# A change to a kernel

A Trainium2 kernel in Tile. Each change is traced through the code before it is run; then its result is given, and at the end why.

## The inputs

From the reference program:

~~~python
D_MODEL = 1024
BATCH = 1
SEQ = 1024
DEPTH = 2
HEAD_DIM = 64
FOURIER_WIDTH = D_MODEL // 4
FOURIER_CH = HEAD_DIM
N_FOURIER_GROUPS = FOURIER_WIDTH // FOURIER_CH
ATTN_WIDTH = D_MODEL // 2
N_Q_HEADS = ATTN_WIDTH // HEAD_DIM
N_KV_HEADS = 2
KV_WIDTH = N_KV_HEADS * HEAD_DIM
MEM_WIDTH = D_MODEL // 4
N_MEM_HEADS = MEM_WIDTH // HEAD_DIM
N_MEM = 256
MIX_WIDTH = FOURIER_WIDTH + ATTN_WIDTH + MEM_WIDTH
IN_WIDTH = FOURIER_WIDTH + ATTN_WIDTH + 2 * KV_WIDTH + MEM_WIDTH
WINDOW = 128
BLOCK = 128
ROPE_THETA = 10000.0
D_FF = -(-8 * D_MODEL // (3 * 256)) * 256
EPS = 1e-6
NEG_INF = -1e30
kernel_name = 'hybrid_fourier_window_memory_encoder'
_drawn_inputs = setup_inputs
def setup_inputs(seed: int = 0) -> dict:
    key = jax.random.key(seed)
    ks = jax.random.split(key, 20)
    f32 = jnp.float32
    def nrm(k, shape, scale):
        return jax.random.normal(k, shape, f32) * scale
    def gain(k, shape):
        return 1.0 + 0.05 * jax.random.normal(k, shape, f32)
    x = jax.random.normal(ks[0], (BATCH, SEQ, D_MODEL), f32)
    mem = jax.random.normal(ks[1], (BATCH, N_MEM, D_MODEL), f32)
    positions = jnp.broadcast_to(jnp.arange(SEQ, dtype=jnp.int32)[None, :], (BATCH, SEQ))
    return {
        'x': x,
        'mem': mem,
        'positions': positions,
        'g_pre_mix': gain(ks[2], (DEPTH, D_MODEL)),
        'w_in': nrm(ks[3], (DEPTH, D_MODEL, IN_WIDTH), D_MODEL ** -0.5),
        'w_fourier': nrm(ks[4], (DEPTH, N_FOURIER_GROUPS, FOURIER_CH, FOURIER_CH), FOURIER_CH ** -0.5),
        'sink': nrm(ks[5], (DEPTH, N_Q_HEADS), 0.5),
        'g_mem': gain(ks[6], (DEPTH, D_MODEL)),
        'w_mem_kv': nrm(ks[7], (DEPTH, D_MODEL, 2 * MEM_WIDTH), D_MODEL ** -0.5),
        'g_grp': gain(ks[8], (DEPTH, MIX_WIDTH)),
        'w_out': nrm(ks[9], (DEPTH, MIX_WIDTH, D_MODEL), MIX_WIDTH ** -0.5),
        'g_post_mix': gain(ks[10], (DEPTH, D_MODEL)),
        'g_pre_ffn': gain(ks[11], (DEPTH, D_MODEL)),
        'w_ffn_in': nrm(ks[12], (DEPTH, D_MODEL, 2 * D_FF), D_MODEL ** -0.5),
        'w_ffn_out': nrm(ks[13], (DEPTH, D_FF, D_MODEL), D_FF ** -0.5),
        'g_post_ffn': gain(ks[14], (DEPTH, D_MODEL)),
    }
def setup_inputs(seed=0):
    import zlib
    import numpy as np
    out = dict(_drawn_inputs(seed))
    spreads = {}
    factors = {'sink': 8.0}
    for name, (base, spread) in spreads.items():
        noise = np.random.default_rng([zlib.crc32(name.encode()), seed]).standard_normal(out[name].shape)
        drawn = base * np.exp(spread * noise) if base else spread * noise
        out[name] = __import__('jax').numpy.asarray(drawn.astype(out[name].dtype))
    for name, factor in factors.items():
        out[name] = (out[name] * factor).astype(out[name].dtype)
    return out
~~~

## The kernel

This version passes the check below. Parts that the changes do not touch are left out, as marked.

~~~python
import math
from contextlib import ExitStack
import numpy as np
import concourse.bass as bass
import concourse.tile as tile
from concourse import mybir
from concourse._compat import with_exitstack
from concourse.masks import make_identity
F32 = mybir.dt.float32
F32R = mybir.dt.float32r
I32 = mybir.dt.int32
AF = mybir.ActivationFunctionType
ALU = mybir.AluOpType
AX = mybir.AxisListType
P = 128
D = 1024
S = 1024
NT = S // P
NK = D // P
DEPTH = 2
HD = 64
FW = 256
# ... lines 23 to 25 left out
NMEM = 256
IN_W = FW + AW + 2 * KVW + MW
DFF = 2816
NFF = DFF // P
EPS = 1e-6
NEG = -1e30
# ... lines 32 to 39 stand in the diff
    parts = []
    top = math.floor(math.log2(value))
    low = top + 1
    rest = value
    for w in widths:
        low -= w
        part = math.floor(rest / 2.0 ** low) * 2.0 ** low
        parts.append(part)
        rest -= part
    return parts, rest
def weave(*streams):
    order = []
    for si, units in enumerate(streams):
        order += [((i + 0.5) / len(units), si, i, u) for i, u in enumerate(units)]
    for *_, u in sorted(order, key=lambda o: o[:3]):
        u()
@with_exitstack
def tile_encoder(ctx: ExitStack, tc: tile.TileContext, T, C, out):
    nc = tc.nc
# ... lines 59 to 65 stand in the diff
        for tag, n in PS_BUFS.items()
    }
    drp = ctx.enter_context(tc.tile_pool(name="drp", bufs=1, space=bass.MemoryType.DRAM))
    uid = [0]
    def nm(s):
        uid[0] += 1
        return f"{s}_{uid[0]}"
    def s8(shape, dt=F32R, name="s"):
# ... lines 74 to 81 stand in the diff
        return psp[tag].tile([P] + list(shape), F32, tag=tag, name=nm(name))
    f32 = lambda ap: ap.bitcast(F32)
    mm = nc.tensor.matmul
    def split(hi, lo, src, lo_eng=None):
        nc.scalar.copy(hi, src)
        (lo_eng or nc.vector).tensor_tensor(out=lo, in0=src, in1=f32(hi), op=ALU.subtract)
    class Acc:
        def __init__(self, dst, n):
            self.dst, self.n, self.i = dst, 3 * n, 0
        def add(self, ah, al, bh, bl):
# ... lines 92 to 94 left out
    ident = cp.tile([P, P], F32, name="ident")
# ... lines 96 to 100 left out
    halfpi = cp.tile([P, 1], F32, name="halfpi")
    nc.vector.memset(halfpi, math.pi / 2)
    mask = cp.tile([P, 3 * P], F32, name="mask")
# ... lines 104 to 109 left out
        out=mask[:, 2 * P : 3 * P], in_=mask[:, 2 * P : 3 * P], pattern=[[-1, P]],
        compare_op=ALU.is_ge, fill=NEG, base=0, channel_multiplier=1,
    )
# ... lines 113 to 119 stand in the diff
        nc.gpsimd.tensor_scalar(out=v, in0=ss, scalar1=1.0 / n, scalar2=EPS, op0=ALU.mult, op1=ALU.add)
        r = sm(width, name)
        nc.gpsimd.tensor_tensor(out=r, in0=v, in1=mhalf[:, 0:width], op=ALU.pow)
        return r
    def gain(row, name):
        g = s4([D], name=name)
# ... lines 126 to 151 stand in the diff
        )
        BIG = 1.5 * 2.0 ** 23
        two_pi = 2 * math.pi
# ... lines 155 to 161 stand in the diff
        def less(dst, n, part, src):
            nc.vector.scalar_tensor_tensor(out=dst, in0=n, scalar=-part, in1=src, op0=ALU.mult, op1=ALU.add)
# ... lines 164 to 170 stand in the diff
        less(ang, n1, p_parts[3], ang)
        less(ang, n2, q_parts[1], ang)
        less(ang, n1, p_parts[4], ang)
        less(ang, n1, p_parts[5], ang)
        less(ang, n2, q_parts[2], ang)
# ... lines 176 to 218 stand in the diff
        pt = ps([512], "zT", tag)
        acc = Acc(pt, NK)
        sl = slice(ci * P, (ci + 1) * P)
        for k in range(NK):
            acc.add(w[k][0][:, sl], w[k][1][:, sl], hsl(hT, half, 0, k), hsl(hT, half, 1, k))
        return pt
    def wmov(w, hT, t, pt):
        half, c = divmod(t, 4)
        sl = slice(c * P, (c + 1) * P)
# ... lines 228 to 242 left out
    class Memory:
# ... lines 244 to 246 left out
        def units(self):
            return [lambda: self.norm(0), lambda: self.norm(1), lambda: self.keys(0), lambda: self.keys(1),
                    lambda: self.values(0), lambda: self.values(1)]
        def norm(self, mt):
# ... lines 251 to 256 left out
            ss = sm(1, "ss")
# ... lines 258 to 260 left out
            for kg in range(2):
# ... lines 262 to 265 left out
                sl = slice(mt * P, mt * P + P)
                split(self.mT[0][kg][:, :, sl], self.mT[1][kg][:, :, sl], pt)
        def m(self, hl, k, sl=slice(0, NMEM)):
# ... lines 269 to 279 left out
        def values(self, mt):
# ... lines 281 to 285 left out
            sl = slice(mt * P, mt * P + P)
# ... lines 287 to 289 left out
    class Mix:
# ... lines 291 to 293 left out
        def fourier_tables(self):
            AB = s4([2, 2, 2, 2, HD], F32R, name="AB")
            nc.vector.memset(f32(AB), 0.0)
            cc = t2([2, P], name="chan")
            nc.sync.dma_start(cc, C["chan"].rearrange("s p c -> p s c"))
            for pr in range(2):
                wf = t2([HD], name="wf")
                nc.sync.dma_start(wf, T["w_fourier"][self.l, 2 * pr : 2 * pr + 2].rearrange("g c e -> (g c) e"))
                for s in range(2):
                    pt = ps([HD], "abp", "pT")
                    mm(pt, cc[:, s, :], wf, start=True, stop=True)
                    for j in range(2):
                        r = slice(64 * j, 64 * j + 64)
                        split(AB[r, pr, 0, s, j, :], AB[r, pr, 1, s, j, :], pt[r])
            self.AB = AB
            self.PQ = {}
        def zf_load(self):
            self.wzf = load_w(self.win, 0, 256, nc.gpsimd)
        def zf(self, half):
# ... lines 313 to 319 stand in the diff
                PQ = s4([2, 2, 2, P], name="PQ")
                self.PQ[half, cp2] = PQ
                for ci in range(2):
                    pq = ps([2, 2, P], "pq", "pT")
                    c = cp2 * 2 + ci
                    sl = slice(c * P, c * P + P)
                    for pr in range(2):
                        acc = Acc(pq[:, pr].rearrange("p a b -> p (a b)"), 1)
                        ab = [self.AB[:, pr, i].rearrange("p a b c -> p (a b c)") for i in range(2)]
                        acc.add(zs[pr][0][:, sl], zs[pr][1][:, sl], ab[0], ab[1])
                    nc.scalar.copy(PQ[:, ci].rearrange("p q r c -> p r q c"), pq)
        def fourier_units(self):
# ... lines 332 to 334 left out
            st = {}
            def even():
                V = {key: t.rearrange("p t q r c -> p t q (r c)") for key, t in self.PQ.items()}
                new = lambda name: s4([2, 2, 256], name=name)
                A = [new("fa") for _ in range(2)]
                st["B"] = B = [new("fb") for _ in range(2)]
                for i in range(2):
                    TT(A[i], V[0, i], V[1, i], ALU.add)
                    TT(B[i], V[0, i], V[1, i], ALU.subtract)
                st["E"] = E = [new("fe") for _ in range(2)]
                TT(E[0], A[0], A[1], ALU.add)
# ... lines 346 to 355 stand in the diff
                for i in range(2):
                    acc.add(th[:, i], tl[:, i], dh[:, i], dl[:, i])
                y = t2([256], name="yfs")
                ss = sm(1, "yfss")
                nc.scalar.activation(y, pt, AF.Square, accum_out=ss)
                rs = rsqrt_mean(ss, FW, 1)
                nc.scalar.activation(y, pt, AF.Copy, scale=rs[:, 0:1])
                pT = ps([2, P], "yfT", "pT")
                for i in range(2):
                    nc.tensor.transpose(pT[:, i, :], y[:, i * P : (i + 1) * P], ident)
                for half in range(2):
                    nc.scalar.copy(
                        self.yf[half].rearrange("p k (c r) -> p k c r", r=8)[:, :, :, r],
                        pT[:, :, half * 64 : half * 64 + 64],
# ... lines 370 to 376 stand in the diff
                    TT(d, E[0][:, 0], E[0][:, 1], ALU.subtract)
                elif r == 2:
                    TT(d[:, 0], E[1][:, 0, 0], E[1][:, 1, 1], ALU.subtract)
                    TT(d[:, 1], E[1][:, 0, 1], E[1][:, 1, 0], ALU.add)
                else:
                    TT(d[:, 0], E[1][:, 0, 0], E[1][:, 1, 1], ALU.add)
                    TT(d[:, 1], E[1][:, 0, 1], E[1][:, 1, 0], ALU.subtract)
                finish(r, d)
            def odd():
                B = st["B"]
                st["O"] = O = [s4([2, 2, 256], name="fo") for _ in range(2)]
                TT(O[0][:, 0, 0], B[0][:, 0, 0], B[1][:, 0, 1], ALU.subtract)
                TT(O[0][:, 0, 1], B[0][:, 0, 1], B[1][:, 0, 0], ALU.add)
                TT(O[1][:, 0, 0], B[0][:, 0, 0], B[1][:, 0, 1], ALU.add)
                TT(O[1][:, 0, 1], B[0][:, 0, 1], B[1][:, 0, 0], ALU.subtract)
                g = t2([2, 256], name="fg")
                h = t2([2, 256], name="fh")
                TT(g, B[0][:, 1], B[1][:, 1], ALU.subtract)
                TT(h, B[0][:, 1], B[1][:, 1], ALU.add)
                TT(O[0][:, 1, 0], g[:, 0], h[:, 1], ALU.subtract)
                TT(O[0][:, 1, 1], h[:, 0], g[:, 1], ALU.add)
                TT(O[1][:, 1, 0], h[:, 0], g[:, 1], ALU.subtract)
                TT(O[1][:, 1, 1], g[:, 0], h[:, 1], ALU.add)
# ... lines 400 to 406 stand in the diff
                    s = R if r == 3 else -R
                    STT(d[:, 0], O[1][:, 1, 1], -s, O[1][:, 0, 0])
                    STT(d[:, 1], O[1][:, 1, 0], s, O[1][:, 0, 1])
                finish(r, d)
            return ([even] + [lambda r=r: e_out(r) for r in (0, 4, 2, 6)] + [odd]
                    + [lambda r=r: o_out(r) for r in (1, 5, 3, 7)])
        def rope(self, src, n, t):
# ... lines 414 to 436 stand in the diff
            nc.tensor.transpose(self.kt[:, c, :], kr.rearrange("p h d -> p (h d)"), ident)
            if c == 3:
                ktf = self.kt.rearrange("p c t -> p (c t)")
                sl = slice(half * 512, half * 512 + 512)
                for g in range(2):
                    dup_stack(self.kst[g][0][:, sl], self.kst[g][1][:, sl], ktf, g)
        def q_load(self, g):
            self.wq = load_w(self.win, FW + g * 256, 256, nc.gpsimd)
            self.qst = self.qst if g else {}
        def q(self, g, t):
            half, c = divmod(t, 4)
            pt = ps([256], "qp")
            wmov(self.wq, self.hT, t, pt)
            qr = self.rope(pt, 4, t).rearrange("p h d -> p (h d)")
            qt = ps([2, P], "qT")
            for pr in range(2):
                nc.tensor.transpose(qt[:, pr, :], qr[:, pr * P : pr * P + P], ident)
            if c == 0:
                self.qst[g, half] = [s4([2, 512], F32R, name="qst") for _ in range(2)]
            for j in range(2):
                q_stack(self.qst[g, half][j][:, :, c * P : c * P + P], qt, j)
        def att_scores(self, g, n):
            k0, k1 = max(0, n - 1), min(NT, n + 2)
# ... lines 460 to 466 stand in the diff
                lhs = self.qst[g, half][h % 2][:, h // 2, c * P : c * P + P]
                for i in range(2):
                    mm(pt, lhs, self.kst[g][i][:, k0 * P : k1 * P], start=i == 0, stop=i == 1)
                nc.vector.tensor_tensor_reduce(
                    out=es_[h // 2][:, h % 2, :W], in0=pt, in1=mask[:, m0 : m0 + W], op0=ALU.add, op1=ALU.max,
                    scale=1.0, scalar=-3e38, accum_out=rmax[:, h : h + 1],
                )
            hs = slice(4 * g, 4 * g + 4)
            nmx = sm(4, "nmx")
# ... lines 476 to 481 left out
            den = sm(4, "den")
# ... lines 483 to 488 left out
            rden = sm(4, "rden")
            nc.vector.reciprocal(rden, den)
            for h in range(4):
                eh = es_[h // 2][:, h % 2, :W]
                nc.gpsimd.tensor_scalar(
                    out=eh, in0=eh, scalar1=rden[:, h : h + 1], scalar2=1.0, op0=ALU.mult, op1=ALU.mult
                )
            return es_
        def att_values(self, g, n, es_, dst):
            k0, k1 = max(0, n - 1), min(NT, n + 2)
            nk = k1 - k0
            av = ps([512], "av", "av")
            for j in range(nk):
                pT = ps([4, P], "pT", "pT")
# ... lines 503 to 536 stand in the diff
        def zm(self, half):
            for pr in range(2):
                pt = wstat(self.wzm, pr, self.hT, half)
                self.zst[half, pr] = s4([2, 512], F32R, name="zst")
# ... lines 541 to 547 stand in the diff
            for b in range(2):
                pt = ps([2, NMEM], "ms", "sc")
                for j in range(2):
                    c = 2 * b + j
                    lhs = self.zst[half, h // 2][:, h % 2, c * P : c * P + P]
                    for i in range(2):
                        mm(pt[:, j], lhs, self.mem.km[h // 2][:, h % 2, i], start=i == 0, stop=i == 1)
                bs = slice(2 * b, 2 * b + 2)
                nc.vector.tensor_reduce(out=rmax[:, bs], in_=pt, axis=AX.X, op=ALU.max)
                nc.vector.tensor_scalar_mul(nmx[:, bs], rmax[:, bs], -QK_SCALE)
# ... lines 558 to 570 stand in the diff
            av = ps([512], "mav", "av")
# ... lines 572 to 617 stand in the diff
            w = 2 * len(parts)
            sq = t2([w, P], name="sq")
            for i, p_ in enumerate(parts):
                nc.scalar.activation(sq[:, 2 * i : 2 * i + 2], p_, AF.Square)
            while w > 1:
                w //= 2
                nc.gpsimd.tensor_tensor(out=sq[:, 0:w], in0=sq[:, 0:w], in1=sq[:, w : 2 * w], op=ALU.add)
# ... lines 625 to 631 left out
        def split_y(self, parts):
            hi, lo = t2([4, P], F32R, name="yh"), t2([4, P], F32R, name="yl")
            for i, p_ in enumerate(parts):
                split(hi[:, 2 * i : 2 * i + 2], lo[:, 2 * i : 2 * i + 2], p_)
            return hi, lo
        def fm(self, t, pmd):
            half, c = divmod(t, 4)
            sl = slice(c * P, c * P + P)
# ... lines 640 to 648 stand in the diff
                    for i in range(2):
                        j = 2 * (1 - gi) + i
# ... lines 651 to 672 stand in the diff
                ns = slice(n * 512, n * 512 + 512)
                pt = ps([512], "mo")
                acc = Acc(pt, 4)
                for i in range(4):
                    w = self.woa[2 + i]
                    acc.add(hi[:, i], lo[:, i], w[0][:, ns], w[1][:, ns])
# ... lines 679 to 690 stand in the diff
        sl = slice(half * 512, half * 512 + 512)
        split(act[0][:, sl], act[1][:, sl], sg)
    def load_ffn_in(l, ff):
# ... lines 694 to 703 stand in the diff
            facc[t] = s4([D], name="facc")
        for n in range(2):
            ns = slice(n * 512, n * 512 + 512)
            pt = ps([512], "fo")
            acc = Acc(pt, CH)
            for a, w in zip(acts, ws):
                sl = slice(t * P, t * P + P)
                acc.add(a[0][:, sl], a[1][:, sl], w[0][:, ns], w[1][:, ns])
            dst = facc[t][:, ns]
            if i == 0:
# ... lines 714 to 720 stand in the diff
    x2d = drp.tile([NT, P, D], F32, name="x2d")
# ... lines 722 to 749 stand in the diff
            qs(1, 0) + qs(1, 1) + [mix.fm_load] + [lambda t=t: mix.fm(t, pmd[t]) for t in range(NT)] + [mix.out_load],
# ... lines 751 to 766 stand in the diff
            if t == 0:
                st["gpf"] = gain(T["g_post_ffn"][l], "gpf")
                if l + 1 < DEPTH:
# ... lines 770 to 809 stand in the diff
    n = np.arange(P, dtype=np.float64)[:, None, None]
    r = np.arange(8, dtype=np.float64)[None, :, None]
    k = np.arange(P, dtype=np.float64)[None, None, :]
    ph = 2 * np.pi * np.mod(n * (8 * k + r), S) / S
    dft = np.stack([np.cos(ph), -np.sin(ph)]).astype(np.float32)
    c = np.arange(HD, dtype=np.float64)
    ph = 2 * np.pi * np.mod(np.outer(c, c), HD) / HD
    chan = np.zeros((2, P, P))
    norm = 1.0 / math.sqrt(S * HD)
# ... lines 819 to 822 left out
    invf = np.exp(step.astype(np.float64)).astype(np.float32)
    return {"dft": dft, "chan": chan.astype(np.float32), "invf": invf}
def kernel(**inputs):
# ... lines 826 to 828 left out
    arrays, T, C = {}, {}, {}
    for name in _INS:
        a = np.ascontiguousarray(inputs[name])
        arrays[f"in_{name}"] = a
        T[name] = nc.dram_tensor(f"in_{name}", a.shape, mybir.dt.from_np(a.dtype), kind="ExternalInput").ap()
    for name, a in _constants().items():
        arrays[f"c_{name}"] = a
        C[name] = nc.dram_tensor(f"c_{name}", a.shape, mybir.dt.from_np(a.dtype), kind="ExternalInput").ap()
# ... lines 837 to 841 left out
~~~

## The check

Each version is built for the chip and then run in the instruction-level simulator with its race detector on. The run must end, and the outputs must be finite and agree with the reference within bounds. A version can fail by a data race, a semaphore race, a deadlock, NaN or inf, wrong values, a read of memory that it has not written, or a refusal by the build. The simulator fills memory that was never written with NaN and refuses most reads of bytes that still belong to an earlier tile. Tile gives a tile its slot at its first write; tiles of one tag take their slots in the order in which the code first writes them, while other ready work may be reordered; a deadlock over slots is found when the kernel is built.

## Change 1, to the kernel above

~~~diff
--- before.py
+++ after.py
@@ -32,8 +32,9 @@
 QK_SCALE = HD ** -0.5
 CH = 2
 NCHUNK = NFF // CH
-N_S4 = 31
-N_T2 = 6
+N_S4 = 25
+N_E = 4
+N_T2 = {"tc": 4, "td": 4, "raw": 3}
 N_SM = 24
 PS_BUFS = {"sc": 2, "pT": 2, "av": 1, "pd": 3}
 def _bits_split(value, widths):
@@ -59,7 +60,9 @@
     cp = ctx.enter_context(tc.tile_pool(name="cp", bufs=1))
     hp = ctx.enter_context(tc.tile_pool(name="hp", bufs=8))
     s4p = ctx.enter_context(tc.tile_pool(name="s4p", bufs=N_S4))
-    t2p = ctx.enter_context(tc.tile_pool(name="t2p", bufs=N_T2))
+    ep1 = ctx.enter_context(tc.tile_pool(name="ep1", bufs=2))
+    ep = ctx.enter_context(tc.tile_pool(name="ep", bufs=N_E))
+    t2p = {tag: ctx.enter_context(tc.tile_pool(name=tag + "p", bufs=n)) for tag, n in N_T2.items()}
     smp = ctx.enter_context(tc.tile_pool(name="smp", bufs=N_SM))
     psp = {
         tag: ctx.enter_context(tc.tile_pool(name="ps_" + tag, bufs=n, space=bass.MemoryType.PSUM))
@@ -74,8 +77,8 @@
         return hp.tile([P] + list(shape), dt, tag="s8", name=nm(name))
     def s4(shape, dt=F32, name="q"):
         return s4p.tile([P] + list(shape), dt, tag="s4", name=nm(name))
-    def t2(shape, dt=F32, name="t"):
-        return t2p.tile([P] + list(shape), dt, tag="t2", name=nm(name))
+    def t2(shape, dt=F32, name="t", tag="td"):
+        return t2p[tag].tile([P] + list(shape), dt, tag=tag, name=nm(name))
     def sm(n, name="v"):
         return smp.tile([P, n], F32, tag="sm", name=nm(name))
     def ps(shape, name="ps", tag="pd"):
@@ -113,7 +116,7 @@
     ggT = cp.tile([P, DEPTH * NK], F32, name="ggT")
     nsink = cp.tile([P, DEPTH, 8], F32, name="nsink")
     psink = cp.tile([P, DEPTH, 8], F32, name="psink")
-    CC = cp.tile([P, NT, HD], F32, name="CC")
+    CC = cp.tile([P, NT, HD // 2], F32, name="CC")
     SS = cp.tile([P, NT, HD], F32, name="SS")
     def rsqrt_mean(ss, n, width, name="rs"):
         v = sm(width, name + "v")
@@ -126,26 +129,26 @@
         nc.sync.dma_start(g, row.partition_broadcast(P))
         return g
     def prep():
-        gg = t2([P], name="gg")
+        gg = s4([P], name="gg")
         nc.sync.dma_start(gg[: DEPTH * NK, :], T["g_grp"].rearrange("l (k p) -> (l k) p", p=P))
         pt = ps([DEPTH * NK], "ggp")
         nc.tensor.transpose(pt, gg[: DEPTH * NK, :], ident[: DEPTH * NK, : DEPTH * NK])
         nc.scalar.copy(ggT, pt)
         nc.sync.dma_start(psink, T["sink"].rearrange("l h -> (l h)").partition_broadcast(P).rearrange("p (l h) -> p l h", l=DEPTH))
         nc.vector.tensor_scalar_mul(nsink, psink, -1.0)
-        pi = t2p.tile([NT, P], I32, tag="t2", name=nm("pi"))
+        pi = s4p.tile([NT, P], I32, tag="s4", name=nm("pi"))
         nc.sync.dma_start(pi, T["positions"].rearrange("o (t p) -> (o t) p", p=P))
-        pf = t2p.tile([NT, P], F32, tag="t2", name=nm("pf"))
+        pf = s4p.tile([NT, P], F32, tag="s4", name=nm("pf"))
         nc.vector.tensor_copy(pf, pi)
         pp_ = ps([NT], "posT")
         nc.tensor.transpose(pp_, pf, ident[:NT, :NT])
         pos = sm(NT, "pos")
         nc.vector.tensor_copy(pos, pp_)
-        invf = t2([HD // 2], name="invf")
+        invf = s4([HD // 2], name="invf")
         nc.sync.dma_start(invf, C["invf"].partition_broadcast(P))
         H = HD // 2
         shp = [NT, H]
-        ang = t2(shp, name="ang")
+        ang = s4(shp, name="ang")
         nc.vector.tensor_tensor(
             out=ang, in0=pos[:, :, None].to_broadcast([P, NT, H]),
             in1=invf[:, None, :].to_broadcast([P, NT, H]), op=ALU.mult,
@@ -155,7 +158,7 @@
         p_parts, p_rest = _bits_split(two_pi * 4096, [7] * 6)
         q_parts, q_rest = _bits_split(two_pi, [12] * 3)
         def count(src, unit, name):
-            n = t2(shp, name=name)
+            n = s4(shp, name=name)
             nc.vector.tensor_scalar(out=n, in0=src, scalar1=1.0 / unit, scalar2=BIG, op0=ALU.mult, op1=ALU.add)
             nc.vector.tensor_scalar_sub(n, n, BIG)
             return n
@@ -164,7 +167,7 @@
         n1 = count(ang, two_pi * 4096, "n1")
         for part in p_parts[:3]:
             less(ang, n1, part, ang)
-        est = t2(shp, name="est")
+        est = s4(shp, name="est")
         less(est, n1, sum(p_parts[3:]), ang)
         n2 = count(est, two_pi, "n2")
         less(ang, n2, q_parts[0], ang)
@@ -176,43 +179,46 @@
         lim = float(np.nextafter(np.float32(math.pi), np.float32(0)))
         nc.vector.tensor_scalar(out=ang, in0=ang, scalar1=lim, scalar2=-lim, op0=ALU.min, op1=ALU.max)
         nc.scalar.activation(SS[:, :, H:HD], ang, AF.Sin)
-        mag = t2(shp, name="mag")
+        mag = s4(shp, name="mag")
         nc.vector.scalar_tensor_tensor(out=mag, in0=ang, scalar=-1.0, in1=ang, op0=ALU.mult, op1=ALU.max)
-        nc.scalar.activation(CC[:, :, 0:H], mag, AF.Sin, bias=halfpi[:, 0:1], scale=-1.0)
+        nc.scalar.activation(CC, mag, AF.Sin, bias=halfpi[:, 0:1], scale=-1.0)
         nc.vector.tensor_scalar_mul(SS[:, :, 0:H], SS[:, :, H:HD], -1.0)
-        nc.vector.tensor_copy(CC[:, :, H:HD], CC[:, :, 0:H])
-    def norm_to_T(x, g, hT, t, tag="pd"):
-        h = s4([D], name="h")
+    def norm_x(x, g, h=None):
+        h = s4([D], name="h") if h is None else h
         ss = sm(1, "ss")
         nc.scalar.activation(h, x, AF.Square, accum_out=ss)
         r = rsqrt_mean(ss, D, 1)
         nc.vector.scalar_tensor_tensor(out=h, in0=x, scalar=r[:, 0:1], in1=g, op0=ALU.mult, op1=ALU.mult)
+        return h
+    def norm_T(h, hT, t, tag="pd"):
         half, c = divmod(t, 4)
+        if c == 0:
+            hT[half] = [[s8([4, 512], name="hT") for _ in range(2)] for _ in range(2)]
         for kg in range(2):
             pt = ps([4, P], "hTp", tag)
             for j in range(4):
                 k = kg * 4 + j
                 nc.tensor.transpose(pt[:, j, :], h[:, k * P : (k + 1) * P], ident)
             split(hT[half][0][kg][:, :, c * P : (c + 1) * P], hT[half][1][kg][:, :, c * P : (c + 1) * P], pt)
-    def new_hT_half():
-        return [[s8([4, 512], name="hT") for _ in range(2)] for _ in range(2)]
     def hsl(hT, half, hl, k, sl=slice(0, 512)):
         return hT[half][hl][k // 4][:, k % 4, sl]
-    def residual(x, f, g):
-        junk = s4([D], name="junk")
+    def residual(x, f, g, h):
         ss = sm(1, "ss")
-        nc.scalar.activation(junk, f, AF.Square, accum_out=ss)
+        nc.scalar.activation(h, f, AF.Square, accum_out=ss)
         r = rsqrt_mean(ss, D, 1)
         nc.vector.scalar_tensor_tensor(out=f, in0=f, scalar=r[:, 0:1], in1=g, op0=ALU.mult, op1=ALU.mult)
         nc.gpsimd.tensor_tensor(out=x, in0=x, in1=f, op=ALU.add)
     def load_w(w, c0, n, lo_eng=None):
         kn = 1024 // n
+        kr = kn // 2
         res = []
         for k0 in range(0, NK, kn):
-            raw = s4([kn, n], name="wr")
-            nc.sync.dma_start(raw, w[k0 * P : (k0 + kn) * P, c0 : c0 + n].rearrange("(k p) c -> p k c", p=P))
             hi, lo = s4([kn, n], F32R, name="wh"), s4([kn, n], F32R, name="wl")
-            split(hi, lo, raw, lo_eng)
+            for j in range(0, kn, kr):
+                raw = t2([kr, n], name="wr", tag="raw")
+                r0 = (k0 + j) * P
+                nc.sync.dma_start(raw, w[r0 : r0 + kr * P, c0 : c0 + n].rearrange("(k p) c -> p k c", p=P))
+                split(hi[:, j : j + kr], lo[:, j : j + kr], raw, lo_eng)
             res += [(hi[:, k], lo[:, k]) for k in range(kn)]
         return res
     def wstat(w, ci, hT, half, tag="pd"):
@@ -313,7 +319,7 @@
             zs = []
             for pr in range(2):
                 pt = wstat(self.wzf, pr, self.hT, half, "sc")
-                zh, zl = t2([512], F32R, name="zfh"), t2([512], F32R, name="zfl")
+                zh, zl = t2([512], F32R, name="zfh", tag="tc"), t2([512], F32R, name="zfl", tag="tc")
                 split(zh, zl, pt)
                 zs.append((zh, zl))
             for cp2 in range(2):
@@ -346,10 +352,11 @@
                 TT(E[1], A[0], A[1], ALU.subtract)
                 self.yf = [s4([2, 512], name="yf") for _ in range(2)]
             def finish(r, dst):
-                raw, th, tl = (t2([2, P], d, name="dft") for d in (F32, F32R, F32R))
+                raw = t2([2, P], name="dftr", tag="raw")
+                th, tl = t2([2, P], F32R, name="dft"), t2([2, P], F32R, name="dft")
                 nc.sync.dma_start(raw, C["dft"][:, :, r, :].rearrange("i p k -> p i k"))
                 split(th, tl, raw, nc.gpsimd)
-                dh, dl = t2([2, 256], F32R, name="dh"), t2([2, 256], F32R, name="dl")
+                dh, dl = t2([2, 256], F32R, name="dh", tag="tc"), t2([2, 256], F32R, name="dl", tag="tc")
                 split(dh, dl, dst)
                 pt = ps([256], "yfp", "sc")
                 acc = Acc(pt, 2)
@@ -370,7 +377,7 @@
                     )
             def e_out(r):
                 E = st["E"]
-                d = t2([2, 256], name="d")
+                d = t2([2, 256], name="d", tag="tc")
                 if r == 0:
                     TT(d, E[0][:, 0], E[0][:, 1], ALU.add)
                 elif r == 4:
@@ -400,7 +407,7 @@
             def o_out(r):
                 R = math.sqrt(0.5)
                 O = st["O"]
-                d = t2([2, 256], name="d")
+                d = t2([2, 256], name="d", tag="tc")
                 if r in (1, 5):
                     STT(d, O[0][:, 1], R if r == 1 else -R, O[0][:, 0])
                 else:
@@ -414,23 +421,26 @@
             a = t2([n, HD], name="ra")
             b = t2([n, HD], name="rb")
             sv = src.rearrange("p (h d) -> p h d", d=HD)
-            nc.vector.tensor_tensor(out=a, in0=sv, in1=CC[:, t, None, :].to_broadcast([P, n, HD]), op=ALU.mult)
+            half = lambda ap: ap.rearrange("p h (s d) -> p h s d", s=2)
+            cc = CC[:, t, None, None, :].to_broadcast([P, n, 2, HD // 2])
+            nc.vector.tensor_tensor(out=half(a), in0=half(sv), in1=cc, op=ALU.mult)
             sw = src.rearrange("p (h s d) -> p h s d", s=2, d=HD // 2)[:, :, ::-1, :]
-            ss = SS[:, t, None, :].to_broadcast([P, n, HD]).rearrange("p h (s d) -> p h s d", s=2)
-            nc.vector.tensor_tensor(out=b.rearrange("p h (s d) -> p h s d", s=2), in0=sw, in1=ss, op=ALU.mult)
+            nc.vector.tensor_tensor(
+                out=half(b), in0=sw, in1=half(SS[:, t, None, :].to_broadcast([P, n, HD])), op=ALU.mult
+            )
             nc.gpsimd.tensor_tensor(out=a, in0=a, in1=b, op=ALU.add)
             return a
         def kv_load(self):
             self.wkv = load_w(self.win, FW + AW, 256, nc.gpsimd)
             self.kst = [[s4([S], F32R, name="kst") for _ in range(2)] for _ in range(2)]
-            self.vst = [s4([4, 2, 2, HD], F32R, name="vst") for _ in range(2)]
+            self.vst = [s4([NT, 2, HD], F32R, name="vst") for _ in range(2)]
             self.kt = None
         def kv(self, t):
             half, c = divmod(t, 4)
             pt = ps([256], "kvp")
             wmov(self.wkv, self.hT, t, pt)
-            vv = pt[:, P : 2 * P].rearrange("p (g d) -> p g d", d=HD)
-            split(self.vst[half][:, c, :, 0, :], self.vst[half][:, c, :, 1, :], vv)
+            for g in range(2):
+                split(self.vst[g][:, t, 0, :], self.vst[g][:, t, 1, :], pt[:, P + g * HD : P + g * HD + HD])
             kr = self.rope(pt[:, 0:P], 2, t)
             if c == 0:
                 self.kt = ps([4, P], "kT", "av")
@@ -460,7 +470,7 @@
             W = (k1 - k0) * P
             m0 = (k0 - (n - 1)) * P
             half, c = divmod(n, 4)
-            es_ = [s4([2, 3 * P], name="e") for _ in range(2)]
+            es_ = [ep.tile([P, 2, 3 * P], F32, tag="e", name=nm("e")) for _ in range(2)]
             rmax = sm(4, "rmax")
             for h in range(4):
                 pt = ps([W], "sc", "sc")
@@ -503,34 +513,38 @@
                 for h in range(4):
                     nc.tensor.transpose(pT[:, h, :], es_[h // 2][:, h % 2, j * P : j * P + P], ident)
                 pf = pT.rearrange("p h q -> p (h q)")
-                ph, pl = t2([512], F32R, name="ph"), t2([512], F32R, name="pl")
+                ph, pl = t2([512], F32R, name="ph", tag="tc"), t2([512], F32R, name="pl", tag="tc")
                 split(ph, pl, pf)
-                lhs = self.vst[(k0 + j) // 4][:, (k0 + j) % 4, g].rearrange("p a d -> p (a d)")
+                lhs = self.vst[g][:, k0 + j].rearrange("p a d -> p (a d)")
                 for i, p_ in enumerate((ph, pl)):
                     mm(av, lhs, p_, start=j == 0 and i == 0, stop=j == nk - 1 and i == 1)
             self.fold(av, dst)
         def fold(self, av, dst):
-            tmp = t2([4, P], name="avl")
-            nc.scalar.copy(tmp[0:64].rearrange("p h q -> p (h q)"), av[64:128])
-            avh = av[0:64].rearrange("p (h s q) -> p s h q", s=2, q=P)
-            tv = tmp[0:64].rearrange("p (h s) q -> p s h q", s=2)
+            cut = lambda ap: ap.rearrange("p (h s q) -> p s h q", s=2, q=P)
+            avh, avl = cut(av[0:64]), cut(av[64:128])
             for s in range(2):
-                nc.vector.tensor_tensor(out=dst[64 * s : 64 * s + 64], in0=avh[:, s], in1=tv[:, s], op=ALU.add)
-        def att_units(self, g, after=None):
+                d = dst[64 * s : 64 * s + 64]
+                nc.scalar.copy(d, avl[:, s])
+                nc.vector.tensor_tensor(out=d, in0=avh[:, s], in1=d, op=ALU.add)
+        def att_units(self, g, after=None, extra=0):
             self.ya = getattr(self, "ya", {})
             st = {}
             def unit(i):
+                if 1 <= i <= NT:
+                    n = i - 1
+                    half, c = divmod(n, 4)
+                    if g == 0 and c == 0:
+                        self.ya[g, half] = s4([2, 512], name="ya")
+                    if g == 0:
+                        dst = self.ya[g, half][:, :, c * P : c * P + P]
+                    else:
+                        dst = self.ya[g, n] = ep1.tile([P, 2, P], F32, tag="y1", name=nm("y1"))
+                    self.att_values(g, n, st.pop(n), dst)
                 if i < NT:
                     st[i] = self.att_scores(g, i)
-                n = i - 1
-                if n >= 0:
-                    half, c = divmod(n, 4)
-                    if c == 0:
-                        self.ya[g, half] = s4([2, 512], name="ya")
-                    self.att_values(g, n, st.pop(n), self.ya[g, half][:, :, c * P : c * P + P])
                 if after is not None:
                     after(i)
-            return [lambda i=i: unit(i) for i in range(NT + 1)]
+            return [lambda i=i: unit(i) for i in range(NT + 1 + extra)]
         def zm_load(self):
             self.wzm = load_w(self.win, FW + AW + 2 * KVW, 256, nc.gpsimd)
             self.zst = {}
@@ -541,7 +555,7 @@
                 for j in range(2):
                     q_stack(self.zst[half, pr][:, j, :], pt, j)
         def mem_scores(self, h, half):
-            e = s4([4, NMEM], name="em")
+            e = [ep.tile([P, 2, NMEM], F32, tag="e", name=nm("em")) for _ in range(2)]
             rmax = sm(4, "mmax")
             nmx = sm(4, "mnx")
             den = sm(4, "mden")
@@ -558,13 +572,13 @@
                 for j in range(2):
                     c = 2 * b + j
                     nc.scalar.activation(
-                        e[:, c], pt[:, j], AF.Exp, bias=nmx[:, c : c + 1], scale=QK_SCALE, accum_out=den[:, c : c + 1]
+                        e[b][:, j], pt[:, j], AF.Exp, bias=nmx[:, c : c + 1], scale=QK_SCALE, accum_out=den[:, c : c + 1]
                     )
             rden = sm(4, "mrd")
             nc.vector.reciprocal(rden, den)
             for b in range(4):
                 nc.gpsimd.tensor_scalar(
-                    out=e[:, b], in0=e[:, b], scalar1=rden[:, b : b + 1], scalar2=1.0, op0=ALU.mult, op1=ALU.mult
+                    out=e[b // 2][:, b % 2], in0=e[b // 2][:, b % 2], scalar1=rden[:, b : b + 1], scalar2=1.0, op0=ALU.mult, op1=ALU.mult
                 )
             return e
         def mem_values(self, h, half, e):
@@ -572,46 +586,46 @@
             for mt in range(2):
                 pT = ps([4, P], "mpT", "pT")
                 for b in range(4):
-                    nc.tensor.transpose(pT[:, b, :], e[:, b, mt * P : mt * P + P], ident)
-                ph, pl = t2([512], F32R, name="mph"), t2([512], F32R, name="mpl")
+                    nc.tensor.transpose(pT[:, b, :], e[b // 2][:, b % 2, mt * P : mt * P + P], ident)
+                ph, pl = t2([512], F32R, name="mph", tag="tc"), t2([512], F32R, name="mpl", tag="tc")
                 split(ph, pl, pT.rearrange("p h q -> p (h q)"))
                 lhs = self.mem.vm[:, mt, h].rearrange("p a d -> p (a d)")
                 for i, p_ in enumerate((ph, pl)):
                     mm(av, lhs, p_, start=mt == 0 and i == 0, stop=mt == 1 and i == 1)
-            tmp = t2([512], name="mavl")
-            nc.scalar.copy(tmp[0:64], av[64:128])
             s = h % 2
-            nc.vector.tensor_tensor(
-                out=self.ym[half][64 * s : 64 * s + 64, h // 2, :], in0=av[0:64], in1=tmp[0:64], op=ALU.add
-            )
+            d = self.ym[half][64 * s : 64 * s + 64, h // 2, :]
+            nc.scalar.copy(d, av[64:128])
+            nc.vector.tensor_tensor(out=d, in0=av[0:64], in1=d, op=ALU.add)
         def mem_units(self):
             todo = [(h, half) for half in range(2) for h in range(4)]
             st = {}
             self.ym = {}
             def unit(i):
-                if i < len(todo):
-                    st[i] = self.mem_scores(*todo[i])
                 if i:
                     h, half = todo[i - 1]
                     if h == 0:
                         self.ym[half] = s4([2, 512], name="ym")
                     self.mem_values(h, half, st.pop(i - 1))
+                if i < len(todo):
+                    st[i] = self.mem_scores(*todo[i])
             return [lambda i=i: unit(i) for i in range(len(todo) + 1)]
         def load_wout(self, ks, hold):
             res = {}
             for k in ks:
-                raw = s4([D], name="wor")
-                nc.sync.dma_start(raw, T["w_out"][self.l, k * P : (k + 1) * P, :])
                 if hold:
                     hi, lo = s4([D], F32R, name="woh"), s4([D], F32R, name="wol")
                 else:
                     w = s8([2, D], name="wo")
                     hi, lo = w[:, 0], w[:, 1]
                 g = ggT[:, self.l * NK + k : self.l * NK + k + 1]
-                nc.scalar.activation(hi, raw, AF.Copy, scale=g)
-                nc.vector.scalar_tensor_tensor(
-                    out=lo, in0=raw, scalar=g, in1=f32(hi), op0=ALU.mult, op1=ALU.subtract
-                )
+                for n in range(2):
+                    ns = slice(n * 512, n * 512 + 512)
+                    raw = t2([512], name="wor", tag="raw")
+                    nc.sync.dma_start(raw, T["w_out"][self.l, k * P : (k + 1) * P, ns])
+                    nc.scalar.activation(hi[:, ns], raw, AF.Copy, scale=g)
+                    nc.vector.scalar_tensor_tensor(
+                        out=lo[:, ns], in0=raw, scalar=g, in1=f32(hi[:, ns]), op0=ALU.mult, op1=ALU.subtract
+                    )
                 res[k] = (hi, lo)
             return res
         def group_scale(self, parts, n):
@@ -640,9 +654,9 @@
             yf, ym = self.yf[half][:, :, sl], self.ym[half][:, :, sl]
             hi, lo = self.split_y((yf, ym))
             rs = self.group_scale((ym,), MW)
-            f = s4([D], name="pm")
             for n in range(2):
                 ns = slice(n * 512, n * 512 + 512)
+                f = t2([512], name="pm")
                 for gi in range(2):
                     pt = ps([512], "mo")
                     acc = Acc(pt, 2)
@@ -651,22 +665,22 @@
                         w = self.wfm[(0, 1, 6, 7)[j]]
                         acc.add(hi[:, j], lo[:, j], w[0][:, ns], w[1][:, ns])
                     if gi == 0:
-                        nc.scalar.activation(f[:, ns], pt, AF.Copy, scale=rs[:, 0:1])
+                        nc.scalar.activation(f, pt, AF.Copy, scale=rs[:, 0:1])
                     else:
-                        nc.vector.tensor_tensor(out=f[:, ns], in0=pt, in1=f[:, ns], op=ALU.add)
-            nc.sync.dma_start(pmd, f)
+                        nc.vector.tensor_tensor(out=f, in0=pt, in1=f, op=ALU.add)
+                nc.sync.dma_start(pmd[:, ns], f)
         def out_load(self):
             self.woa = self.load_wout((2, 3, 4, 5), True)
             self.gpost = gain(T["g_post_mix"][self.l], "gpost")
             self.gffn = gain(T["g_pre_ffn"][self.l], "gffn")
-        def out(self, t, xsrc, pmd, x1, hT):
+        def out(self, t, xsrc, pmd, x1):
             half, c = divmod(t, 4)
             sl = slice(c * P, c * P + P)
             f = s4([D], name="f")
             nc.sync.dma_start(f, pmd)
             x = s4([D], name="xr")
             nc.sync.dma_start(x, xsrc)
-            parts = [self.ya[g, half][:, :, sl] for g in range(2)]
+            parts = [self.ya[0, half][:, :, sl], self.ya[1, t]]
             hi, lo = self.split_y(parts)
             rs = self.group_scale(parts, AW)
             for n in range(2):
@@ -679,12 +693,13 @@
                 nc.vector.scalar_tensor_tensor(
                     out=f[:, ns], in0=pt, scalar=rs[:, 0:1], in1=f[:, ns], op0=ALU.mult, op1=ALU.add
                 )
-            residual(x, f, self.gpost)
+            h = s4([D], name="h")
+            residual(x, f, self.gpost, h)
             nc.sync.dma_start(x1, x)
-            norm_to_T(x, self.gffn, hT, t)
+            return norm_x(x, self.gffn, h)
     def ffn_in(w, hT, half, act):
         gt = wstat(w[0], 0, hT, half, "sc")
-        sg = t2([512], name="silu")
+        sg = t2([512], name="silu", tag="tc")
         nc.scalar.activation(sg, gt, AF.Silu)
         ut = wstat(w[1], 0, hT, half, "pT")
         nc.vector.tensor_tensor(out=sg, in0=ut, in1=sg, op=ALU.mult)
@@ -694,10 +709,12 @@
         w = T["w_ffn_in"][l]
         return [load_w(w, ff * P, P), load_w(w, DFF + ff * P, P)]
     def load_ffn_out(l, ff):
-        raw = s4([D], name="wfr")
-        nc.sync.dma_start(raw, T["w_ffn_out"][l, ff * P : (ff + 1) * P, :])
         hi, lo = s4([D], F32R, name="wfh"), s4([D], F32R, name="wfl")
-        split(hi, lo, raw)
+        for n in range(2):
+            ns = slice(n * 512, n * 512 + 512)
+            raw = t2([512], name="wfr", tag="raw")
+            nc.sync.dma_start(raw, T["w_ffn_out"][l, ff * P : (ff + 1) * P, ns])
+            split(hi[:, ns], lo[:, ns], raw)
         return hi, lo
     def ffn_out(i, acts, ws, facc, t):
         if i == 0:
@@ -714,7 +731,6 @@
                 nc.scalar.copy(dst, pt)
             else:
                 nc.vector.tensor_tensor(out=dst, in0=pt, in1=dst, op=ALU.add)
-    prep()
     x_in = T["x"].rearrange("b (t p) d -> (b t) p d", p=P)
     x_out = out.rearrange("b (t p) d -> (b t) p d", p=P)
     x1d = drp.tile([NT, P, D], F32, name="x1d")
@@ -722,28 +738,29 @@
     pmd = drp.tile([NT, P, D], F32, name="pmd")
     hT = [None, None]
     gpre = gain(T["g_pre_mix"][0], "gpre")
+    hx = {}
     def start_tile(t):
-        if t % 4 == 0:
-            hT[t // 4] = new_hT_half()
-        x = s4([D], name="x")
-        nc.sync.dma_start(x, x_in[t])
-        norm_to_T(x, gpre, hT, t, "pd")
+        if t < NT:
+            x = s4([D], name="x")
+            nc.sync.dma_start(x, x_in[t])
+            hx[t] = norm_x(x, gpre)
+        if t:
+            norm_T(hx.pop(t - 1), hT, t - 1)
     mem = Memory(0)
     mix = Mix(0, hT, mem)
-    for t in range(4):
+    for t in range(3):
         start_tile(t)
     mix.zf_load()
+    start_tile(3)
+    start_tile(4)
     mix.fourier_tables()
-    weave([lambda t=t: start_tile(t) for t in range(4, 8)], [lambda: mix.zf(0), mix.kv_load])
-    for u in mem.units():
-        u()
+    prep()
+    kvs = lambda h: [lambda t=t: mix.kv(t) for t in range(4 * h, 4 * h + 4)]
+    qs = lambda g, h: [lambda t=t: mix.q(g, t) for t in range(4 * h, 4 * h + 4)]
+    weave([lambda t=t: start_tile(t) for t in range(5, 9)], [lambda: mix.zf(0), mix.kv_load] + kvs(0))
     for l in range(DEPTH):
-        kvs = lambda h: [lambda t=t: mix.kv(t) for t in range(4 * h, 4 * h + 4)]
-        qs = lambda g, h: [lambda t=t: mix.q(g, t) for t in range(4 * h, 4 * h + 4)]
-        for u in kvs(0):
-            u()
-        mix.zf(1)
-        weave(mix.fourier_units(), kvs(1) + [mix.zm_load, lambda: mix.zm(0), lambda: mix.zm(1), lambda: mix.q_load(0)])
+        weave(mem.units(), [lambda: mix.zf(1)] + kvs(1))
+        weave(mix.fourier_units(), [mix.zm_load, lambda: mix.zm(0), lambda: mix.zm(1), lambda: mix.q_load(0)])
         weave(mix.mem_units(), qs(0, 0) + qs(0, 1) + [lambda: mix.q_load(1)])
         weave(
             mix.att_units(0),
@@ -751,16 +768,26 @@
         )
         xs = x_in if l == 0 else x2d
         h2 = [None, None]
+        hs = {}
+        facc, acts, ws, wn = {}, {}, {}, {}
+        def ffn_load(ff):
+            if ff < NFF:
+                wn[ff] = load_ffn_in(l, ff)
+        def ffn_half(ff, half):
+            if half == 0:
+                acts[ff] = [s4([S], F32R, name="act") for _ in range(2)]
+            ffn_in(wn[ff], h2, half, acts[ff])
         def after(i):
-            t = i - 2
-            if t >= 0:
-                if t % 4 == 0:
-                    h2[t // 4] = new_hT_half()
-                mix.out(t, xs[t], pmd[t], x1d[t], h2)
-        for u in mix.att_units(1, after):
+            if i >= 3:
+                norm_T(hs.pop(i - 3), h2, i - 3)
+            if 2 <= i < NT + 2:
+                hs[i - 2] = mix.out(i - 2, xs[i - 2], pmd[i - 2], x1d[i - 2])
+            if i == 6:
+                ffn_load(0)
+            if i == 8:
+                ffn_half(0, 0)
+        for u in mix.att_units(1, after, 2):
             u()
-        after(NT + 1)
-        facc, acts, ws = {}, {}, {}
         nhT = [None, None]
         st = {}
         def last_tile(t):
@@ -770,40 +797,51 @@
                     st["gpn"] = gain(T["g_pre_mix"][l + 1], "gpre")
             x = s4([D], name="xo")
             nc.sync.dma_start(x, x1d[t])
-            residual(x, facc[t], st["gpf"])
+            h = s4([D], name="h")
+            residual(x, facc[t], st["gpf"], h)
             nc.sync.dma_start(x_out[t] if l == DEPTH - 1 else x2d[t], x)
             if l + 1 < DEPTH:
-                if t % 4 == 0:
-                    nhT[t // 4] = new_hT_half()
-                norm_to_T(x, st["gpn"], nhT, t, "pT")
+                st[t] = norm_x(x, st["gpn"], h)
         def out_tile(i, t):
-            fs = range(i * CH, i * CH + CH)
-            ffn_out(i, [acts[f] for f in fs], [ws[f] for f in fs], facc, t)
+            if t < NT:
+                fs = range(i * CH, i * CH + CH)
+                ffn_out(i, [acts[f] for f in fs], [ws[f] for f in fs], facc, t)
             if i == NCHUNK - 1:
-                last_tile(t)
-        wn = load_ffn_in(l, 0)
-        for ff in range(NFF):
-            w = wn
-            if ff + 1 < NFF:
-                wn = load_ffn_in(l, ff + 1)
+                if t < NT:
+                    last_tile(t)
+                if l + 1 < DEPTH and t:
+                    norm_T(st.pop(t - 1), nhT, t - 1, "pT")
+        def out_chunk(i, t0=0, t1=NT):
+            return [lambda t=t: out_tile(i, t) for t in range(t0, t1)]
+        for ff in range(NFF - 2):
+            ffn_load(ff + 1)
             ws[ff] = load_ffn_out(l, ff)
-            acts[ff] = [s4([S], F32R, name="act") for _ in range(2)]
             for half in range(2):
-                ffn_in(w, h2, half, acts[ff])
+                if ff or half:
+                    ffn_half(ff, half)
             if ff >= CH and ff % CH == 0:
-                for t in range(NT):
-                    out_tile(ff // CH - 1, t)
+                for u in out_chunk(ff // CH - 1):
+                    u()
+        f0, f1 = NFF - 2, NFF - 1
+        ffn_load(f1)
+        ws[f0] = load_ffn_out(l, f0)
+        ffn_half(f0, 0)
+        for u in out_chunk(NCHUNK - 2):
+            u()
+        ws[f1] = load_ffn_out(l, f1)
+        ffn_half(f1, 0)
         i = NCHUNK - 1
+        weave(out_chunk(i, 0, 4), [lambda: ffn_half(f0, 1), lambda: ffn_half(f1, 1)])
         if l + 1 < DEPTH:
             mem = Memory(l + 1)
             mix = Mix(l + 1, nhT, mem)
-            weave([lambda t=t: out_tile(i, t) for t in range(4)], mem.units())
             mix.zf_load()
             mix.fourier_tables()
-            weave([lambda t=t: out_tile(i, t) for t in range(4, 8)], [lambda: mix.zf(0), mix.kv_load])
+            out_tile(i, 4)
+            weave(out_chunk(i, 5, 9), [lambda: mix.zf(0), mix.kv_load] + kvs(0))
         else:
-            for t in range(NT):
-                out_tile(i, t)
+            for u in out_chunk(i, 4, 8):
+                u()
 _INS = ['x', 'mem', 'positions', 'g_pre_mix', 'w_in', 'w_fourier', 'sink', 'g_mem', 'w_mem_kv',
         'g_grp', 'w_out', 'g_post_mix', 'g_pre_ffn', 'w_ffn_in', 'w_ffn_out', 'g_post_ffn']
 def _constants():
~~~

### Trace

1. The diff, hunk by hunk.
- Constants and pools: `s4p` 31 → 25 slots. `t2` is cut into `tc` 4, `td` 4 and `raw` 3. New `ep` (tag e, 4) and `ep1` (tag y1, 2).
- `CC` is halved to `[P, NT, 32]`.
- `prep`: temporaries move to s4, and the call moves to just before the first `kvs`.
- `norm_to_T` becomes `norm_x` plus `norm_T`; `residual` takes `h`; `load_w` stages half-size `raw`.
- `zf` and `finish` get tags. `rope` views `CC` in 4-D. `vst` is indexed by g.
- Score tiles go to `ep`. `fold` and `mem_values` stage the low half in the destination. `y1` is per tile.
- Units run values before scores.
- `load_wout`, `load_ffn_out` and `fm` work in 512-column halves.
- The driver is re-woven, with the FFN start and end overlapped.

2. Space. Old slots: 31·4 + 6·2 = 136 KiB. New: 25·4 + (4+4+3)·2 + 4·3 + 2·1 = 136 KiB, and `CC` gives back 1 KiB. No growth.

3. Shapes. `load_w` with n=256 has kn=4, kr=2, raw `[2,256]`; with n=128, kn=8, kr=4, raw `[4,128]`. Both fill 2 KiB, and rows `(k0+j)*P` cover all of hi and lo. In `rope`, `half(sv)` is `[P,n,2,32]` and cc broadcasts to the same shape. The activation writes `CC` whole. `vst[g]` holds 8·2·64 words = 4 KiB, written at `[:, t, 0/1]` and read at `[:, k0 + j]`, g by g. These agree.

4. Is `fold` legal? `nc.scalar.copy(d, avl[:, s])` reads PSUM partitions 64–127 and writes `dst` at 64s; then the add takes `avh` from PSUM partition 0 and `d` from SBUF at 64s. The Trainium skill's quadrant hazard concerns two SBUF inputs, and VectorE may take one PSUM tensor input. There is one of each here. `d` is written by the copy before it is read, and the in-place add uses one identical pattern. The `ym` version has the same form. Legal.

5. Are the moved names written before they are read? `prep` precedes the weave holding `kvs(0)`, so `SS`, `CC`, `ggT` and `psink` exist. `zf(0)` needs `hT[0]`, finished by `norm_T(3)` inside `start_tile(4)`. `start_tile(8)` does only `norm_T(7)`. In layer 1's preparation `out_tile(i, 4)` finishes `nhT[0]` before `zf(0)`, and t=8 finishes tile 7.

6. `att_units(1, after, 2)` gives i=0..10. i=2: out(0). i=3: norm_T(0), out(1). i=6: norm_T(3), out(4), `ffn_load(0)`. i=8: `ffn_half(0, 0)` with `h2[0]` complete. i=9: norm_T(6), out(7). i=10: norm_T(7). The loop skips ff=0, half=0, matching i=8. For y1, unit i writes y1[i-1] while y1[i-2] awaits out(i-2): two live in two slots.

7. Small tags. `zf`: four tc tiles, four slots. `finish`: d, dh, dl make three tc; th, tl, y three td. `fm`: hi, lo, sq, f fill td; the second f takes the slot of sq or of the first f. e: two pieces live, since values precede scores. These fit.

8. hp, 8 slots. `nhT[0]` first writes in `norm_T(0)`, after `ffn_half(f1, 0)`, the last read of `h2[0]`. `nhT[1]` first writes at out 5, after both half-1 units. `wfm` is finished before `h2[1]` is needed. No overflow.

9. s4, early layer. During `values(0)` beside kv: PQ 4, wkv 4, kst 4, vst 2, mT 4, km 2, value weights 4, vm 1 = 25 if the unprinted Memory tiles are all s4. That inference just fits, but its lines are left out. Fourier with zm peaks near 21; memory attention near 23; `out` in att(1): kst 2, vst 1, qst 4, ya 2, gains 2, woa 8, f/x/h 3 = 22.

10. s4, FFN, ff=4: facc 8, acts[2,3] 4, ws[2,3] 4, wn[4] 4, wn[5] 4 = 24. `ws[4]` wants 25 and 26. Does this lock? The slots are returned by `out_chunk(1)`, which is later in code but reads only acts 2–3, ws 2–3 and facc, and uses pd. It needs neither `ws[4]` nor `acts[4]`, and creates no s4 tile. It is ready work and may go first. `ffn_half(4)` can stall holding tc, which `out_chunk(1)` does not need. The same holds at f0=20.

11. s4, final weave. `out_tile(10,0)`: facc 8, acts 4, ws 4, wn[20], wn[21] 8 = 24; gpf, gpn, x, h ask for 28. Could the release sit behind them? `ffn_half(f0,1)` comes at .25 with its pT tile before `norm_T(0)`'s at .375, and it creates no s4 tile; it frees 4, leaving 20. Then 20+4 = 24. The other unit's ut does queue in pT behind `norm_T(0)` and `norm_T(1)`, so wn[21]'s up weights stay; t=1 then has facc 7, acts 4, ws 4, wn[21] 4, gains 2, h0, x1, h1 = 24. No cycle.

12. s4, next-layer weave, out 6: facc 2, acts 4, ws 4, gains 2, h5 1, wzf 4, AB 1, PQ 2, wkv 4 = 24, then x and h make 26. `norm_T(5)` follows in code but depends only on h5 and pT, so it can run and return a slot; tile 7's `ffn_out` is independent too. At out 7 acts and ws have had their last read before x. Closed by that independence.

13. Tail indices. ff=18 emits chunk 8 (16, 17), then chunk 9 (18, 19), then chunk 10 (20, 21). Tiles 0–3 of chunk 10 read only columns 0–511, written by half 0; half 1 is complete before tile 4.

14. Weighing. No wrong index, unwritten read or illegal operand appeared. The riskiest new access is the 26th s4 tile, `ws[4]`'s lo, closed by `out_chunk(1)` reading nothing that waits on it. What remains is a slot deadlock through the unprinted Memory lines, where the count comes to exactly 25. The forecast is a pass, with deadlock as the leading alternative.

Verdict before the run: it passes the check (chance of passing: 77 in 100).

### Result

The version passed the check.

## Why change 1 passed

A near version read memory that it had not written, or went out of bounds:

~~~text
RuntimeError: Attempt to read data for sbuf tensor hT_1797_9395 (id: 1214) accessed memory that's potentially conflicting with
  - hT_926_4042 (line 77, id: 665)
~~~

From that version to this one:

~~~diff
--- before.py
+++ after.py
@@ -838,5 +838,6 @@
             mix.zf_load()
             mix.fourier_tables()
-            weave(out_chunk(i, 4, 9), [lambda: mix.zf(0), mix.kv_load] + kvs(0))
+            out_tile(i, 4)
+            weave(out_chunk(i, 5, 9), [lambda: mix.zf(0), mix.kv_load] + kvs(0))
         else:
             for u in out_chunk(i, 4, 8):
~~~

The change splits `norm_to_T` in two, and `out_tile` runs `norm_T(st.pop(t - 1), nhT, t - 1, "pT")` one tile late. Columns 384 to 511 of `nhT[0]` are therefore written only inside `out_tile(i, 4)`. `mix.zf(0)` reads all 512 columns through `hsl`.

`weave` sorts by (i + 0.5) / length. In the near version `out_chunk(i, 4, 9)` has 5 units, so tile 4 sits at 0.1. The other stream has 6 units, so `zf(0)` sits at 0.083 and comes first in code order. Its matmuls then read a quarter of the tile before the code writes it. The message fits: a read of `hT_1797_9395` met bytes of `hT_926_4042`. The reader is likely the `wstat` matmul in `zf(0)`, and the older tile likely one of layer 0's `h2`; the message names neither.

Here `out_tile(i, 4)` stands alone before the weave, so the quarter is written first. Layer 0 has the same guard in `start_tile(4)`. Before the change, tile 3 transposed itself inside its own unit, so `nhT[0]` was complete before `zf(0)`.

The rule is the checker's: it refuses most reads of bytes that still belong to an earlier tile.

On a chip. No chip run of this version is shown, and a pass in the simulator leaves that open.

The trace in hindsight. The forecast was right. Step 5 decided it: "`out_tile(i, 4)` finishes `nhT[0]` before `zf(0)`", exactly the line the near version lacks.

Recounted: 136 KiB of pools before and after in step 2; 24 plus 2 slots at ff=4 in step 10; 24 at t=1 in step 11; 24 plus 2 at out 6 in step 12.

Step 9 rests on left-out Memory lines, and its "near 21" and "near 23" are not itemised. Steps 10 to 12 rest on ready work being reordered. The pass settles the slot-deadlock doubt for this build. Step 14 ranks the 26th s4 slot as riskiest, though the near failure lay at step 5's place.

To carry over. When a producer is split so that each unit finishes the previous tile, compute the weave positions and check that the unit writing the last column group precedes, in code order, the first reader of the whole tile.
